# A change to a kernel

A Trainium2 kernel in Tile. Each change is traced through the code before it is run; then its result is given, and at the end why.

## The inputs

From the reference program:

~~~python
D_MODEL = 2048
BATCH = 1
SEQ = 256
DEPTH = 1
MEM_LEN = 256
HEAD_DIM = 128
CONV_WIDTH = D_MODEL // 2
ATTN_WIDTH = D_MODEL - CONV_WIDTH
N_ATTN_HEADS = ATTN_WIDTH // HEAD_DIM
CONV_KERNEL = 31
MOBA_BLOCK = 256
MOBA_TOPK = 3
MOBA_Q_CHUNK = 16
N_XATTN_HEADS = 4
XATTN_HEAD_DIM = 128
XATTN_WIDTH = N_XATTN_HEADS * XATTN_HEAD_DIM
D_FF = 5632
ROPE_THETA = 10000.0
RMS_EPS = 1e-6
LN_EPS = 1e-5
FFN_RES_SCALE = 0.5
IN_PROJ_WIDTH = 2 * CONV_WIDTH + 3 * ATTN_WIDTH
NEG_INF = -1e30
kernel_name = 'hybrid_conformer_moba_macaron_layer'
_drawn_inputs = setup_inputs
def setup_inputs(seed: int = 0) -> dict:
    key = jax.random.key(seed)
    ks = jax.random.split(key, 26)
    L = DEPTH
    def w(k, shape, fan_in):
        return jax.random.normal(k, shape, jnp.float32) * (fan_in ** -0.5)
    def gain(k, n):
        return 1.0 + 0.05 * jax.random.normal(k, (L, n), jnp.float32)
    def small(k, shape):
        return 0.02 * jax.random.normal(k, shape, jnp.float32)
    return {
        'x': jax.random.normal(ks[0], (BATCH, SEQ, D_MODEL), jnp.float32),
        'mem': jax.random.normal(ks[1], (BATCH, MEM_LEN, D_MODEL), jnp.float32),
        'ffn1_pre_g': gain(ks[2], D_MODEL),
        'ffn1_w_gu': w(ks[3], (L, D_MODEL, 2 * D_FF), D_MODEL),
        'ffn1_w_down': w(ks[4], (L, D_FF, D_MODEL), D_FF),
        'ffn1_post_g': gain(ks[5], D_MODEL),
        'mix_pre_g': gain(ks[6], D_MODEL),
        'w_in': w(ks[7], (L, D_MODEL, IN_PROJ_WIDTH), D_MODEL),
        'conv_w_dw': w(ks[8], (L, CONV_KERNEL, CONV_WIDTH), CONV_KERNEL),
        'conv_b_dw': small(ks[9], (L, CONV_WIDTH)),
        'conv_ln_g': gain(ks[10], CONV_WIDTH),
        'conv_ln_b': small(ks[11], (L, CONV_WIDTH)),
        'w_out': w(ks[12], (L, CONV_WIDTH + ATTN_WIDTH, D_MODEL), CONV_WIDTH + ATTN_WIDTH),
        'mix_post_g': gain(ks[13], D_MODEL),
        'xattn_pre_g': gain(ks[14], D_MODEL),
        'mem_g': gain(ks[15], D_MODEL),
        'xattn_w_q': w(ks[16], (L, D_MODEL, XATTN_WIDTH), D_MODEL),
        'xattn_w_kv': w(ks[17], (L, D_MODEL, 2 * XATTN_WIDTH), D_MODEL),
        'xattn_w_o': w(ks[18], (L, XATTN_WIDTH, D_MODEL), XATTN_WIDTH),
        'xattn_post_g': gain(ks[19], D_MODEL),
        'ffn2_pre_g': gain(ks[20], D_MODEL),
        'ffn2_w_gu': w(ks[21], (L, D_MODEL, 2 * D_FF), D_MODEL),
        'ffn2_w_down': w(ks[22], (L, D_FF, D_MODEL), D_FF),
        'ffn2_post_g': gain(ks[23], D_MODEL),
    }
def setup_inputs(seed=0):
    import zlib
    import numpy as np
    out = dict(_drawn_inputs(seed))
    spreads = {}
    factors = {'conv_ln_b': 4.165, 'ffn2_pre_g': 2.994, 'ffn2_post_g': 4.301}
    for name, (base, spread) in spreads.items():
        noise = np.random.default_rng([zlib.crc32(name.encode()), seed]).standard_normal(out[name].shape)
        drawn = base * np.exp(spread * noise) if base else spread * noise
        out[name] = __import__('jax').numpy.asarray(drawn.astype(out[name].dtype))
    for name, factor in factors.items():
        out[name] = (out[name] * factor).astype(out[name].dtype)
    return out
~~~

## The kernel

This version passes the check below. Parts that the changes do not touch are left out, as marked.

~~~python
from collections import deque
from contextlib import ExitStack
import concourse.bass as bass
import concourse.tile as tile
from concourse import mybir
from concourse._compat import with_exitstack
F32 = mybir.dt.float32
F32R = mybir.dt.float32r
AF = mybir.ActivationFunctionType
ALU = mybir.AluOpType
AX = mybir.AxisListType
P = 128
S = 256
D = 2048
KT = D // P
DFF = 5632
NG = DFF // 512
KF = DFF // P
TAPS = 31
HEADS = 8
XH = 4
RMS_EPS = 1e-6
LN_EPS = 1e-5
SCALE = 128.0 ** -0.5
RAW, HI, LO, TMP = 4, 4, 3, 2
STEP_DVE, STEP_ACT, STEP_POOL = 1.2, 1.3, 2.4
TAIL = 3
KV_AT1 = [36, 37, 38, 39]
KV_AT2 = [6, 7, 8, 9]
M_COS, M_SIN, M_MASK, M_W = 0, 256, 512, 896
M_PROD = M_W + 8 * TAPS
S_G1, S_GM, S_GX, S_GMEM, S_G2 = 0, 16, 32, 48, 64
S_CW, S_CB, S_LG, S_LB = 80, 80 + 8 * TAPS, 88 + 8 * TAPS, 96 + 8 * TAPS
S_W = 104 + 8 * TAPS
class Background:
    def __init__(self):
        self.main = deque()
        self.dve = deque()
        self.pool = deque()
        self.credit = [0.0, 0.0, 0.0]
    def add(self, fn, dve=0.0, act=0.0, pool=0.0):
        self.main.append((fn, dve, act, pool))
    def cut(self):
        self.main.append(None)
    def urgent(self, pieces):
        for fn, dve, act in reversed(pieces):
            self.main.appendleft(None)
            self.main.appendleft((fn, dve, act, 0.0))
    def spend(self, dve, act, pool):
        for n, c in enumerate((dve, act, pool)):
            self.credit[n] -= c
    def step(self):
        self.credit = [min(c + d, d) for c, d in zip(self.credit, (STEP_DVE, STEP_ACT, STEP_POOL))]
        while self.main:
            p = self.main.popleft()
            if p is None:
                break
            p[0]()
            self.spend(*p[1:])
        while self.dve and self.credit[0] > 0:
            self.dve.popleft()()
            self.spend(0.4, 0.0, 0.0)
        while self.pool and self.credit[1] > 0 and self.credit[2] > 0:
            self.pool.popleft()()
            self.spend(0.0, 0.4, 0.7)
    def flush(self):
        while self.main:
            p = self.main.popleft()
            if p is not None:
                p[0]()
    def flush_taps(self):
        while self.dve or self.pool:
            for q in (self.dve, self.pool):
                if q:
                    q.popleft()()
class Weights:
    def __init__(self, nc, pool, chunk, sm):
        self.nc, self.pool, self.chunk, self.sm = nc, pool, chunk, sm
        self.entries = []
        self.raw, self.hi, self.lo = {}, {}, {}
        self.n_raw = self.n_hi = self.n_lo = self.pos = 0
        self.marks = []
        self.limit = None
    def add(self, src, gains=None, key=None):
        self.entries.append((src, gains, key))
    def load(self, upto):
        while self.n_raw < min(upto + 1, len(self.entries)):
            t = self.pool.tile([P, 1024], F32, name="raw", bufs=RAW)
            src = self.entries[self.n_raw][0]
            for c in (slice(0, 512), slice(512, 1024)) if self.n_raw == 0 else (slice(0, 1024),):
                self.nc.sync.dma_start(t[:, c], src[:, c])
            self.raw[self.n_raw] = t
            self.n_raw += 1
    def parts(self, i):
        gains = self.entries[i][1]
        if gains is None:
            return [(slice(0, 1024), None)]
        n = 1024 // len(gains)
        return [(slice(e * n, (e + 1) * n), self.sm[:, g:g + 1]) for e, g in enumerate(gains)]
    def split_hi(self, upto):
        while self.n_hi < min(upto + 1, len(self.entries)):
            i = self.n_hi
            self.load(i)
            key = self.entries[i][2]
            if key is not None:
                c = self.chunk().rearrange("p a b c -> p (a b c)")
                self.hi[key] = c[:, 0:1024]
                self.lo[key] = c[:, 1024:2048]
            else:
                key = i
                self.hi[key] = self.pool.tile([P, 1024], F32R, name="hi", bufs=HI)
            for c, g in self.parts(i):
                if g is None:
                    self.nc.scalar.activation(self.hi[key][:, c], self.raw[i][:, c], AF.Copy)
                else:
                    self.nc.scalar.activation(self.hi[key][:, c], self.raw[i][:, c], AF.Copy, scale=g)
            self.n_hi += 1
    def split_lo(self, upto):
        while self.n_lo < min(upto + 1, len(self.entries)):
            i = self.n_lo
            self.split_hi(i)
            key = self.entries[i][2]
            if key is None:
                key = i
                self.lo[key] = self.pool.tile([P, 1024], F32R, name="lo", bufs=LO)
            raw = self.raw.pop(i)
            for c, g in self.parts(i):
                h = self.hi[key][:, c].bitcast(F32)
                if g is None:
                    self.nc.vector.tensor_tensor(self.lo[key][:, c], raw[:, c], h, ALU.subtract)
                else:
                    self.nc.vector.scalar_tensor_tensor(self.lo[key][:, c], raw[:, c], g, h,
                                                        ALU.mult, ALU.subtract)
            self.n_lo += 1
    def ahead(self, hi=None, lo=None):
        i = self.pos
        hi = HI - 1 if hi is None else hi
        lo = LO - 1 if lo is None else lo
        top = len(self.entries) if self.limit is None else self.limit
        self.split_hi(min(i + hi, top + HI - TAIL))
        self.split_lo(min(i + lo, top))
        self.load(self.n_lo - 1 + RAW)
    def mark(self):
        self.marks.append(len(self.entries) - 1)
    def take(self):
        while self.entries[self.pos][2] is not None:
            self.pos += 1
        i = self.pos
        self.split_lo(i)
        self.pos += 1
        return self.hi.pop(i), self.lo.pop(i)
    def held(self, key):
        return self.hi.pop(key), self.lo.pop(key)
@with_exitstack
def layer_kernel(ctx: ExitStack, tc: tile.TileContext, x, mem, eye, consts, smalls, post_g,
                 f1_gu, f1_down, w_in, w_out, x_q, x_k, x_v, x_o, f2_gu, f2_down, out):
    nc = tc.nc
    cp = ctx.enter_context(tc.tile_pool(name="cp", bufs=1))
    wp = ctx.enter_context(tc.tile_pool(name="wp", bufs=3))
    ap = ctx.enter_context(tc.tile_pool(name="ap", bufs=1))
    pp = ctx.enter_context(tc.tile_pool(name="pp", bufs=8, space=bass.MemoryType.PSUM))
    ctx.enter_context(tc.manual_schedule())
    bg = Background()
    def bank():
        return pp.tile([P, 512], F32, name="ps")
    def tmp():
        return ap.tile([P, 512], F32, name="tmp", bufs=TMP)
    def chunk(dt=F32R):
        if dt == F32R:
            return ap.tile([P, 4, 2, 256], F32R, tag="chunk", bufs=15, name="ck")
        return ap.tile([P, 2048], F32, tag="chunk", bufs=15, name="cf")
    def scal(n=1):
        return ap.tile([P, n], F32, name=f"scal{n}", bufs=10)
    def two(v):
        return v.rearrange("p (a b) -> p a b", a=2)
    def bc2(rb):
        return rb[:, None, :].to_broadcast([P, 2, 256])
    h = cp.tile([P, 2, D], F32, name="h")
    ident = cp.tile([P, P], F32, name="ident")
    nc.scalar.dma_start(ident, eye)
    sm = cp.tile([P, S_W], F32, name="sm")
    nc.scalar.dma_start(sm[:, 0:S_CW], smalls[:, 0:S_CW])
    warm = cp.tile([P, 1], F32, name="warm")
    nc.vector.memset(warm, 1.0)
    nc.scalar.activation(warm, warm, AF.Silu)
    ones = cp.tile([P, P], F32, name="ones")
    nc.vector.memset(ones, 1.0)
    eps = cp.tile([P, 2], F32, name="eps")
    nc.vector.memset(eps[:, 0:1], RMS_EPS)
    nc.vector.memset(eps[:, 1:2], LN_EPS)
    W = Weights(nc, wp, chunk, sm)
    def add_ffn(gu, down, gain, extra):
        for g in range(NG):
            for k in range(KT):
                W.add(gu[g, k], [gain + k] * (2 if len(W.entries) == 0 else 1))
        for hf in range(2):
            for k in range(KF):
                W.add(down[hf, k])
                extra(hf, k)
        W.mark()
    def kv_extra(half, hf, k, at):
        if hf == 1 and k in at:
            u = at.index(k)
            W.add(x_k[half, u], [S_GMEM + 4 * u + e for e in range(4)], ("k", half, u))
    add_ffn(f1_gu, f1_down, S_G1, lambda hf, k: kv_extra(0, hf, k, KV_AT1))
    for n in range(32):
        u = 2 * (n % 8)
        W.add(w_in[n // 16, n % 16], [S_GM + u, S_GM + u + 1])
    for g in (3, 2, 4):
        for k in range(KT):
            W.add(w_in[g, k], [S_GM + k])
    for hf in range(2):
        for k in range(KT):
            W.add(w_out[hf, k])
            kv_extra(1, hf, k, KV_AT2)
    W.mark()
    for u in range(8):
        W.add(x_q[u], [S_GX + 2 * u, S_GX + 2 * u + 1])
    for u in range(8):
        W.add(x_v[u // 4, u % 4], [S_GMEM + 4 * (u % 4) + e for e in range(4)])
        if u >= 2:
            W.add(x_o[(u - 2) // 4, (u - 2) % 4], None, ("o", u - 2))
    for u in (6, 7):
        W.add(x_o[u // 4, u % 4], None, ("o", u))
    add_ffn(f2_gu, f2_down, S_G2, lambda hf, k: None)
    def step(mm, k):
        W.ahead()
        hi, lo = W.take()
        mm(k, hi, lo)
        bg.step()
    def rsqrt_of(ssq, n, eps_col, scale):
        s1 = ssq
        if n > 1:
            s1 = scal()
            nc.vector.reduce_sum(s1, ssq, axis=AX.X)
        s2 = scal()
        nc.scalar.activation(s2, s1, AF.Sqrt, bias=eps[:, eps_col:eps_col + 1], scale=scale)
        r = scal()
        nc.vector.reciprocal(r, s2)
        return r
    def transposes(src):
        ps = bank()
        for i in range(4):
            nc.tensor.transpose(ps[:, i * P:(i + 1) * P], src[:, i * P:(i + 1) * P], ident)
        return ps.rearrange("p (k s) -> p k s", k=4)
    def square_sum(src, dst):
        junk = tmp()
        nc.scalar.activation(junk[:, :src.shape[-1]], src, AF.Square, accum_out=dst)
    def make_hi(hi, src):
        nc.scalar.activation(hi, src, AF.Copy)
    def make_lo(lo, src, hi):
        nc.vector.tensor_tensor(lo, src, hi.bitcast(F32), ALU.subtract)
    class Rows:
        def __init__(self, src):
            self.src = src
            self.xT = [None] * 4
            self.ps = {}
            self.ssq = [scal(4) for _ in range(2)]
        def tr(self, t, c):
            if self.xT[c] is None:
                self.xT[c] = chunk()
            self.ps[t, c] = transposes(self.src(t, c))
        def part(self, t, c, e):
            return self.xT[c][:, :, e, t * P:(t + 1) * P]
        def hi(self, t, c):
            make_hi(self.part(t, c, 0), self.ps[t, c])
        def lo(self, t, c):
            make_lo(self.part(t, c, 1), self.ps.pop((t, c)), self.part(t, c, 0))
        def sq(self, t, c):
            square_sum(self.src(t, c), self.ssq[t][:, c:c + 1])
        def rstd(self):
            self.rs = [rsqrt_of(self.ssq[t], 4, 0, 1.0 / D) for t in range(2)]
        def diag(self):
            self.dg = tmp()[:, 0:256]
            for t in range(2):
                nc.vector.tensor_scalar(self.dg[:, t * P:(t + 1) * P], ident, self.rs[t], None, ALU.mult)
        def bcast(self):
            ps = bank()
            nc.tensor.matmul(ps[:, :256], ones, self.dg, start=True, stop=True)
            self.rb = ap.tile([P, 256], F32, name="rb", bufs=2)
            nc.scalar.copy(self.rb, ps[:, :256])
        def x(self, k):
            return self.xT[k // 4][:, k % 4]
        def queue_chunk(self, c, before=None):
            for t in range(2):
                if before is not None:
                    bg.add(lambda t=t: before(t, c), dve=0.66)
                bg.add(lambda t=t: self.tr(t, c))
            bg.cut()
            for t in range(2):
                bg.add(lambda t=t: self.hi(t, c), act=0.5)
                bg.add(lambda t=t: self.lo(t, c), dve=0.6)
            bg.cut()
        def queue_sq(self, c):
            for t in range(2):
                bg.add(lambda t=t: self.sq(t, c), act=0.6)
        def queue_norm(self, done=0):
            for c in range(done, 4):
                self.queue_sq(c)
                bg.cut()
            bg.add(self.rstd, dve=0.4, act=0.4)
            bg.add(self.diag, dve=0.4)
            bg.cut()
            bg.add(self.bcast, act=0.4)
            bg.cut()
    def h_rows(t, c):
        return h[:, t, c * 512:(c + 1) * 512]
    def proj_T(regions, first, last, hi, lo, xk, parts_first=False):
        if parts_first:
            for e in range(2):
                for j, (ps, o) in enumerate(regions):
                    nc.tensor.matmul(ps[:, o:o + 256], hi[:, j * P:(j + 1) * P], xk[:, e, :],
                                     start=first and o == 0 and e == 0, stop=False, skip_group_check=True)
            for j, (ps, o) in enumerate(regions):
                nc.tensor.matmul(ps[:, o:o + 256], lo[:, j * P:(j + 1) * P], xk[:, 0, :],
                                 start=False, stop=last, skip_group_check=True)
            return
        for j, (ps, o) in enumerate(regions):
            w = hi[:, j * P:(j + 1) * P]
            nc.tensor.matmul(ps[:, o:o + 256], w, xk[:, 0, :], start=first and o == 0, stop=False,
                             skip_group_check=True)
            nc.tensor.matmul(ps[:, o:o + 256], w, xk[:, 1, :], start=False, stop=False,
                             skip_group_check=True)
        for j, (ps, o) in enumerate(regions):
            nc.tensor.matmul(ps[:, o:o + 256], lo[:, j * P:(j + 1) * P], xk[:, 0, :],
                             start=False, stop=last, skip_group_check=True)
    def proj(pss, first, last, hi, lo, xk, t, n0=0):
        xh = xk[:, 0, t * P:(t + 1) * P]
        xl = xk[:, 1, t * P:(t + 1) * P]
        cols = [slice((n0 + n) * 512, (n0 + n + 1) * 512) for n in range(len(pss))]
        for ps, c in zip(pss, cols):
            nc.tensor.matmul(ps, xh, hi[:, c], start=first, stop=False)
        for ps, c in zip(pss, cols):
            nc.tensor.matmul(ps, xl, hi[:, c], start=False, stop=False)
        for ps, c in zip(pss, cols):
            nc.tensor.matmul(ps, xh, lo[:, c], start=False, stop=last)
    def regions_of(pss):
        return [(b, o) for b in pss for o in (0, 256)]
    class Post:
        def __init__(self, row, factor):
            self.gb = chunk(F32)
            nc.scalar.dma_start(self.gb, bass.AP(tensor=post_g.tensor, offset=post_g.offset + row * D,
                                                 ap=[[0, P], [1, D]]))
            self.factor = factor
            self.ssq = [scal(4) for _ in range(2)]
            self.fg = [None, None]
            self.rs = [None, None]
        def cols(self, t, c):
            if self.fg[c // 2] is None:
                self.fg[c // 2] = ap.tile([P, 2, 1024], F32, tag="fg", bufs=2, name="fg")
            return self.fg[c // 2][:, t, (c % 2) * 512:(c % 2 + 1) * 512]
        def gain(self, t, c, ps):
            nc.vector.tensor_tensor(self.cols(t, c), ps, self.gb[:, c * 512:(c + 1) * 512], ALU.mult)
        def square(self, t, c, ps):
            square_sum(ps, self.ssq[t][:, c:c + 1])
        def early(self, t):
            s1 = scal()
            nc.vector.reduce_sum(s1, self.ssq[t][:, 0:3], axis=AX.X)
            self.bias = scal()
            nc.vector.tensor_scalar(self.bias, s1, self.factor / D, self.factor * RMS_EPS, ALU.mult, ALU.add)
        def rstd(self, t):
            s2 = scal()
            nc.scalar.activation(s2, self.ssq[t][:, 3:4], AF.Sqrt, bias=self.bias, scale=self.factor / D)
            self.rs[t] = scal()
            nc.vector.reciprocal(self.rs[t], s2)
        def update(self, t, c):
            nc.vector.scalar_tensor_tensor(h_rows(t, c), self.cols(t, c), self.rs[t], h_rows(t, c),
                                           ALU.mult, ALU.add)
    def down(nk, lhs, post, hook=None, tail=TAIL, keep=False):
        for hf in range(2):
            pss = [[bank() for _ in range(2)] for _ in range(2)]
            held = []
            def mm(k, hi, lo):
                if hf == 1 and k >= nk - tail:
                    held.append((k, hi, lo))
                    return
                for t in range(2):
                    proj(pss[t], k == 0, k == nk - 1, hi, lo, lhs(k), t)
# ... lines 379 to 396 left out
        W.limit = None
# ... lines 398 to 405 left out
        return pss[1]
    def boundary(post, last, rows, fillers):
        fillers = deque(fillers)
        def fill():
            if fillers:
                fillers.popleft()()
# ... lines 412 to 440 left out
        queue_rest(post, rows)
    def queue_rest(post, rows, early=False):
        for c in (2, 3):
            if not early:
# ... lines 445 to 450 left out
            bg.add(lambda c=c: rows.lo(0, c), dve=0.6)
            bg.add(lambda c=c: rows.tr(1, c))
            bg.cut()
            bg.add(lambda c=c: rows.hi(1, c), act=0.5)
            bg.add(lambda c=c: rows.lo(1, c), dve=0.6)
        rows.queue_sq(2)
        bg.cut()
        rows.queue_norm(3)
    def warm_sqrt():
        nc.scalar.activation(scal(), eps[:, 0:1], AF.Sqrt)
    def queue_gate(G, U, rows, hi_, lo_):
        box = []
        def gate():
            box.append(tmp())
            nc.vector.tensor_tensor(two(box[0]), two(G), bc2(rows.rb), ALU.mult)
            nc.scalar.activation(box[0], box[0], AF.Silu)
        def product():
            s = box[0]
            nc.vector.tensor_tensor(s, U, s, ALU.mult)
            nc.vector.tensor_tensor(two(s), two(s), bc2(rows.rb), ALU.mult)
            make_hi(hi_, two(s))
        bg.add(gate, dve=0.6, act=0.5)
        bg.cut()
        bg.add(product, dve=1.2, act=0.5)
        bg.cut()
        bg.add(lambda: make_lo(lo_, two(box[0]), hi_), dve=0.6)
    def gate_up(rows):
        hT = []
        for g in range(NG):
            G = [bank() for _ in range(2)]
            U = [bank() for _ in range(2)]
            def mm(k, hi, lo):
                proj_T(regions_of(G + U), k == 0, k == KT - 1, hi, lo, rows.x(k), g == 0 and k == 0)
            for k in range(KT):
                step(mm, k)
            ck = chunk()
            hT.append(ck)
            for i in range(2):
                queue_gate(G[i], U[i], rows, ck[:, 2 * i:2 * i + 2, 0, :], ck[:, 2 * i:2 * i + 2, 1, :])
            bg.cut()
        return hT
    def softmax(srcs, dsts, d):
        nm, ss, r = scal(2), scal(2), scal(2)
        def peak():
            for t in range(2):
                nc.vector.reduce_max(nm[:, t:t + 1], srcs[t], axis=AX.X, negate=True)
            for t in range(2):
                nc.scalar.activation(dsts[t], srcs[t], AF.Exp, bias=nm[:, t:t + 1], accum_out=ss[:, t:t + 1])
        def scale():
            nc.vector.reciprocal(r, ss)
            for t in range(2):
                nc.vector.tensor_scalar(dsts[t], dsts[t], r[:, t:t + 1], None, ALU.mult)
        return peak, scale
    mem_rows = []
    def mem_prep():
        raws = [chunk(F32) for _ in range(2)]
        for t in range(2):
            nc.scalar.dma_start(raws[t], mem[t * P:(t + 1) * P, :])
        m = Rows(lambda t, c: raws[t][:, c * 512:(c + 1) * 512])
        mem_rows.append(m)
        for _ in range(3):
            bg.cut()
        for c in range(4):
            m.queue_chunk(c)
        m.queue_norm()
    kT = [ap.tile([P, 2, 256], F32, name="kT0"), None]
    def kv_k(half):
        box = []
        def piece(u):
            if u == 0:
                box.append(bank())
            ps = box[0]
            hi, lo = W.held(("k", half, u))
            for e in range(4):
                k = 4 * u + e
                proj_T([(ps, 0), (ps, 256)], k == 0, k == KT - 1, hi[:, e * 256:], lo[:, e * 256:],
                       mem_rows[0].x(k))
            if u == 3:
                nc.vector.tensor_tensor(kT[half], two(ps), bc2(mem_rows[0].rb), ALU.mult)
        return [lambda u=u: piece(u) for u in range(4)]
    rows = Rows(h_rows)
    for c in range(4):
        for t in range(2):
            nc.sync.dma_start(h_rows(t, c), x[t * P:(t + 1) * P, c * 512:(c + 1) * 512])
        W.load(c)
    nc.scalar.dma_start(sm[:, S_CW:S_W], smalls[:, S_CW:S_W])
    for t in range(2):
        rows.tr(t, 0)
    rows.hi(0, 0)
    nc.vector.tensor_copy(rows.part(1, 0, 0), rows.ps[1, 0])
    for t in range(2):
        rows.lo(t, 0)
    for c in range(1, 4):
        rows.queue_chunk(c)
    rows.queue_norm()
    def ffn1_hook(hf, k):
        if hf == 1 and k == 8:
            mem_prep()
    hT = gate_up(rows)
    post = Post(0, 4.0)
    last = down(KF, lambda k: hT[k // 4][:, k % 4], post, ffn1_hook)
    rows = Rows(h_rows)
    boundary(post, last, rows, kv_k(0))
    mx = chunk(F32)
    nc.scalar.dma_start(mx[:, 0:M_W], consts)
    cosr = mx[:, M_COS:M_COS + 256]
    sinr = mx[:, M_SIN:M_SIN + 256]
    mask = mx[:, M_MASK:M_MASK + 384]
    whalf = mx[:, M_W:M_W + 8 * TAPS]
    def tables():
        nc.vector.tensor_tensor(cosr, cosr, rows.rb, ALU.mult)
        nc.vector.tensor_tensor(sinr, sinr, rows.rb, ALU.mult)
        nc.vector.tensor_scalar(whalf, sm[:, S_CW:S_CW + 8 * TAPS], 0.5, None, ALU.mult)
    bg.add(tables, dve=1.0)
    bg.cut()
    yv = ap.tile([P, 2048], F32, tag="fg", bufs=2, name="yv").rearrange("p (c s) -> p c s", c=8)
    cv = ap.tile([P, 2048], F32, tag="fg", bufs=2, name="cv").rearrange("p (c s) -> p c s", c=8)
# ... lines 568 to 584 left out
    def in_group():
        pss = [bank() for _ in range(4)]
        def mm(k, hi, lo):
            proj_T(regions_of(pss), k == 0, k == KT - 1, hi, lo, rows.x(k))
        for k in range(KT):
            step(mm, k)
        return pss
    def glu_group(q):
        pss = [bank() for _ in range(2)]
        def mm(u, hi, lo):
            for e in range(2):
                k = 2 * u + e
                proj_T(regions_of(pss), k == 0, k == KT - 1, hi[:, e * 512:], lo[:, e * 512:], rows.x(k))
        for u in range(8):
            step(mm, u)
        box = []
        def gate():
            box.append(tmp())
            nc.vector.tensor_tensor(two(box[0]), two(pss[1]), bc2(rows.rb), ALU.mult)
            nc.scalar.activation(box[0], box[0], AF.Tanh, scale=0.5)
        def product():
            nc.vector.scalar_tensor_tensor(box[0], box[0], 1.0, pss[0], ALU.add, ALU.mult)
            nc.gpsimd.tensor_tensor(yv[:, 2 * q:2 * q + 2, :], two(box[0]), bc2(rows.rb), ALU.mult)
            for s in range(TAPS):
                bg.dve.append(lambda s=s: tap_dve(2 * q, s))
                bg.pool.append(lambda s=s: tap_pool(2 * q + 1, s))
        bg.add(gate, dve=0.6, act=0.5)
        bg.cut()
        bg.add(product, dve=0.7, pool=1.2)
        bg.cut()
    def queue_rope(pss, dst, on_dve):
        for n, i in enumerate((0, 2, 1, 3)):
            sw = [None]
            def swap(i=i, sw=sw):
                sw[0] = tmp()
                nc.scalar.copy(sw[0][0:64], pss[i][64:128])
                nc.scalar.copy(sw[0][64:128], pss[i][0:64])
            def turn(i=i, sw=sw):
                d = dst[:, i * 512:(i + 1) * 512]
                nc.vector.tensor_tensor(two(d), two(pss[i]), bc2(cosr), ALU.mult)
                nc.gpsimd.tensor_tensor(two(sw[0]), two(sw[0]), bc2(sinr), ALU.mult)
                (nc.vector if on_dve else nc.gpsimd).tensor_tensor(d, d, sw[0], ALU.add)
# ... lines 627 to 633 left out
    def attn_stages(hh):
# ... lines 635 to 647 left out
        def soft():
            pr = att[0][:, o:o + 384]
            nc.vector.scalar_tensor_tensor(pr, st["s"][:, 0:384], SCALE, mask, ALU.mult, ALU.add)
            st["p"] = [pr[:, 0:P], pr[:, P:384]]
            st["sm"] = softmax(st["p"], st["p"], None)
            st["sm"][0]()
        def scale():
            st["sm"][1]()
        def turn():
# ... lines 657 to 682 left out
    def queue_ln():
# ... lines 684 to 688 left out
        def sums():
            nc.gpsimd.tensor_tensor(two(acc), cv[:, 0:2, :], cv[:, 2:4, :], ALU.add)
            for i in (4, 6):
                nc.gpsimd.tensor_tensor(two(acc), two(acc), cv[:, i:i + 2, :], ALU.add)
        def means():
            st["m"] = mps = bank()
            for e in range(2):
                nc.tensor.matmul(mps[:, :256], ones, acc[:, e * 256:(e + 1) * 256], start=e == 0, stop=e == 1)
            nc.vector.tensor_scalar(mean, mps[:, :256], 1.0 / 1024, None, ALU.mult)
# ... lines 698 to 704 left out
        def squares():
            st["v"] = bank()
            for e in range(2):
                nc.tensor.matmul(st["v"][:, :256], ones, acc[:, e * 256:(e + 1) * 256], start=e == 0, stop=e == 1)
        def spread():
            nc.scalar.activation(sd, st["v"][:, :256], AF.Sqrt, bias=eps[:, 1:2], scale=1.0 / 1024)
            nc.vector.reciprocal(rv, sd)
        def act(i):
            cc = cv[:, 2 * i:2 * i + 2, :]
            nc.vector.tensor_tensor(cc, cc, bc2(rv), ALU.mult)
# ... lines 715 to 719 left out
        bg.add(sums, pool=3.7)
# ... lines 721 to 723 left out
        bg.add(means, dve=0.3)
# ... lines 725 to 731 left out
        bg.add(spread, dve=1.7, act=0.4)
# ... lines 733 to 736 left out
    def split_conv():
        def first():
            cT[0:2] = [chunk(), chunk()]
        def hi(i):
            c = slice(2 * (i % 2), 2 * (i % 2) + 2)
            make_hi(cT[i // 2][:, c, 0, :], cv[:, 2 * i:2 * i + 2, :])
        def lo(i):
            c = slice(2 * (i % 2), 2 * (i % 2) + 2)
            make_lo(cT[i // 2][:, c, 1, :], cv[:, 2 * i:2 * i + 2, :], cT[i // 2][:, c, 0, :])
# ... lines 746 to 752 left out
    pss = in_group()
# ... lines 754 to 756 left out
    def mm_v(k, hi, lo):
        for t in range(2):
            proj(vps[t], k == 0, k == KT - 1, hi, lo, rows.x(k), t)
# ... lines 760 to 767 left out
    def v_rows(t):
        for n in range(2):
            nc.vector.tensor_scalar(vm[:, t, n * 512:(n + 1) * 512], vps[t][n], rows.rs[t], None, ALU.mult)
    bg.urgent([(lambda t=t: v_rows(t), 1.2, 0.0) for t in range(2)])
    queue_heads(range(4))
    for _ in range(2):
        bg.cut()
    split_conv()
    pss = in_group()
# ... lines 777 to 781 left out
    post = Post(1, 1.0)
    last = down(KT, lambda k: cT[k // 4][:, k % 4], post)
    rows = Rows(h_rows)
# ... lines 785 to 789 left out
    def mm_q(u, hi, lo):
        for e in range(2):
            k = 2 * u + e
            proj_T(regions_of(qps), k == 0, k == KT - 1, hi[:, e * 512:], lo[:, e * 512:], rows.x(k))
# ... lines 794 to 802 left out
    def x_scores(hh):
        q = qx[:, hh * 256:(hh + 1) * 256]
        stx[hh] = sps = bank()
        for t in range(2):
            nc.tensor.matmul(sps[:, t * 256:(t + 1) * 256], q[:, t * P:(t + 1) * P], kT[hh // 2][:, hh % 2, :],
                             start=True, stop=True)
    def x_soft(hh):
        pr = [px[:, hh * 512 + t * 256:hh * 512 + (t + 1) * 256] for t in range(2)]
        stx["f", hh] = softmax([stx[hh][:, t * 256:(t + 1) * 256] for t in range(2)], pr, None)
        stx["p", hh] = pr
        stx["f", hh][0]()
    def x_turn(hh):
        tv = two(bank())
        for t in range(2):
            for kt in range(2):
                nc.tensor.transpose(tv[:, kt, t * P:(t + 1) * P], stx["p", hh][t][:, kt * P:(kt + 1) * P], ident)
        nc.scalar.copy(two(pxT[:, hh * 512:(hh + 1) * 512]), tv)
# ... lines 820 to 841 left out
    def v_out(c):
        for t in range(2):
            nc.vector.tensor_scalar(vx[:, c, t], vps[c][:, t * 256:(t + 1) * 256], mem_rows[0].rs[t], None,
                                    ALU.mult)
# ... lines 846 to 853 left out
    post = Post(2, 1.0)
    def x_values(hh):
        o_ = bank()
        for t in range(2):
            nc.tensor.matmul(o_[:, :256], vx[:, hh // 2, t, (hh % 2) * P:(hh % 2 + 1) * P],
                             pxT[:, hh * 512 + t * 256:hh * 512 + (t + 1) * 256], start=t == 0, stop=t == 1)
        make_hi(oT[:, hh, 0, :], o_[:, :256])
        make_lo(oT[:, hh, 1, :], o_[:, :256], oT[:, hh, 0, :])
# ... lines 862 to 866 left out
    for hf in range(2):
# ... lines 868 to 870 left out
    rows = Rows(h_rows)
# ... lines 872 to 907 left out
    hT = gate_up(rows)
    post = Post(3, 4.0)
    first, last = down(KF, lambda k: hT[k // 4][:, k % 4], post, keep=True)
    def store(t, c):
        nc.sync.dma_start(out[0, t * P:(t + 1) * P, c * 512:(c + 1) * 512], h_rows(t, c))
    def update_pool(t, c):
        v = tmp()
        nc.scalar.activation(v, post.cols(t, c), AF.Copy, scale=post.rs[t])
        nc.gpsimd.tensor_tensor(h_rows(t, c), h_rows(t, c), v, ALU.add)
# ... lines 917 to 932 left out
    update_pool(1, 1)
    post.gain(1, 3, last[1])
    post.update(1, 2)
    store(1, 2)
    store(1, 1)
    post.update(1, 3)
    store(1, 3)
def _arrange(i):
    import numpy as np
    def cols(g):
        return np.asarray(g).reshape(-1, P).T
    def gu(w):
        return w.reshape(KT, P, 2, NG, 512).transpose(3, 0, 1, 2, 4).reshape(NG, KT, P, 1024)
    def halves(w, nk):
        return w.reshape(nk, P, 2, 1024).transpose(2, 0, 1, 3)
    def quads(w):
        return w.reshape(4, 4, P, 2, 256).transpose(3, 0, 2, 1, 4).reshape(2, 4, P, 1024)
    def pairs(w):
        return w.reshape(8, 2, P, 512).transpose(0, 2, 1, 3).reshape(8, P, 1024)
    w = {n: np.asarray(a) for n, a in i.items()}
    inv = (1.0 / (10000.0 ** (np.arange(0, 128, 2, dtype=np.float32) / np.float32(128)))).astype(np.float32)
    ang = (np.arange(S, dtype=np.float32)[None, :] * inv[:, None]).astype(np.float32)
    cos, sin = np.cos(ang), np.sin(ang)
    mask = np.zeros((P, 384), np.float32)
    mask[:, 0:P] = mask[:, 256:] = np.where(np.arange(P)[None, :] <= np.arange(P)[:, None], 0.0, -1e30)
    consts = np.concatenate([np.concatenate([cos, cos]),
                             np.concatenate([-sin, sin]), mask], axis=1).astype(np.float32)
    cw = w["conv_w_dw"][0].reshape(TAPS, 8, P).transpose(2, 1, 0).reshape(P, 8 * TAPS)
    smalls = np.concatenate([cols(w["ffn1_pre_g"][0]), cols(w["mix_pre_g"][0]), cols(w["xattn_pre_g"][0]),
                             cols(w["mem_g"][0]), cols(w["ffn2_pre_g"][0]), cw, cols(w["conv_b_dw"][0]),
                             cols(w["conv_ln_g"][0]), cols(w["conv_ln_b"][0])], axis=1)
    post = np.concatenate([w["ffn1_post_g"], w["mix_post_g"], w["xattn_post_g"], w["ffn2_post_g"]], axis=0)
    wi = w["w_in"][0].reshape(KT, P, 5, 1024)
    a, g, q, k, v = (wi[:, :, n] for n in range(5))
    ag = np.stack([a, g]).reshape(2, 8, 2, P, 4, 256).transpose(4, 1, 3, 2, 0, 5).reshape(2, KT, P, 1024)
    w_in = np.stack([ag[0], ag[1], v,
                     np.concatenate([q[..., :512], k[..., :512]], -1),
                     np.concatenate([q[..., 512:], k[..., 512:]], -1)])
    kv = w["xattn_w_kv"][0]
    return [("x", w["x"][0]), ("mem", w["mem"][0]), ("eye", np.eye(P, dtype=np.float32)), ("consts", consts), ("smalls", smalls), ("post_g", post),
            ("f1_gu", gu(w["ffn1_w_gu"][0])), ("f1_down", halves(w["ffn1_w_down"][0], KF)),
            ("w_in", w_in), ("w_out", halves(w["w_out"][0], KT)),
            ("x_q", pairs(w["xattn_w_q"][0])), ("x_k", quads(kv[:, :512])), ("x_v", quads(kv[:, 512:])),
            ("x_o", halves(w["xattn_w_o"][0], XH)),
            ("f2_gu", gu(w["ffn2_w_gu"][0])), ("f2_down", halves(w["ffn2_w_down"][0], KF))]
def kernel(**inputs):
    import numpy as np
    import concourse.bacc as _bacc
    import concourse.tile as _tile
    from concourse import mybir as _mybir
    from concourse.bass_utils import run_bass_kernel_spmd as _run
    nc = _bacc.Bacc("TRN2", target_bir_lowering=False, num_devices=1)
    arrays, args = {}, []
    for name, a in _arrange(inputs):
        a = np.ascontiguousarray(a)
        arrays[f"in_{name}_dram"] = a
        args.append(nc.dram_tensor(f"in_{name}_dram", a.shape, _mybir.dt.from_np(a.dtype),
                                   kind="ExternalInput").ap())
    args.append(nc.dram_tensor("out_0_dram", (1, S, D), F32, kind="ExternalOutput").ap())
# ... lines 992 to 996 left out
~~~

## The check

Each version is built for the chip and then run in the instruction-level simulator with its race detector on. The run must end, and the outputs must be finite and agree with the reference within bounds. A version can fail by a data race, a semaphore race, a deadlock, NaN or inf, wrong values, a read of memory that it has not written, or a refusal by the build. The simulator fills memory that was never written with NaN and refuses most reads of bytes that still belong to an earlier tile. Tile gives a tile its slot at its first write; tiles of one tag take their slots in the order in which the code first writes them, while other ready work may be reordered; a deadlock over slots is found when the kernel is built.

## Change 1, to the kernel above

~~~diff
--- before.py
+++ after.py
@@ -25,6 +25,8 @@
 RAW, HI, LO, TMP = 4, 4, 3, 2
 STEP_DVE, STEP_ACT, STEP_POOL = 1.2, 1.3, 2.4
 TAIL = 3
+X_AT = [0, 1, 3, 5]
+MEM_AT = [20, 22, 24, 26]
 KV_AT1 = [36, 37, 38, 39]
 KV_AT2 = [6, 7, 8, 9]
 M_COS, M_SIN, M_MASK, M_W = 0, 256, 512, 896
@@ -77,43 +79,53 @@
     def __init__(self, nc, pool, chunk, sm):
         self.nc, self.pool, self.chunk, self.sm = nc, pool, chunk, sm
         self.entries = []
-        self.raw, self.hi, self.lo = {}, {}, {}
+        self.raw, self.hi, self.lo, self.chunks = {}, {}, {}, {}
         self.n_raw = self.n_hi = self.n_lo = self.pos = 0
         self.marks = []
         self.limit = None
-    def add(self, src, gains=None, key=None):
-        self.entries.append((src, gains, key))
+    def add(self, src, gains=(None,), key=None, rows=False, loads=1):
+        self.entries.append((src, gains, key, rows, loads))
     def load(self, upto):
         while self.n_raw < min(upto + 1, len(self.entries)):
             t = self.pool.tile([P, 1024], F32, name="raw", bufs=RAW)
-            src = self.entries[self.n_raw][0]
-            for c in (slice(0, 512), slice(512, 1024)) if self.n_raw == 0 else (slice(0, 1024),):
-                self.nc.sync.dma_start(t[:, c], src[:, c])
+            src, loads = self.entries[self.n_raw][0], self.entries[self.n_raw][4]
+            n = 1024 // loads
+            for e in range(loads):
+                self.nc.sync.dma_start(t[:, e * n:(e + 1) * n], src[:, e * n:(e + 1) * n])
             self.raw[self.n_raw] = t
             self.n_raw += 1
-    def parts(self, i):
-        gains = self.entries[i][1]
-        if gains is None:
-            return [(slice(0, 1024), None)]
+    def parts(self, i, whole):
+        _, gains, _, rows, _ = self.entries[i]
+        raw = self.raw[i]
         n = 1024 // len(gains)
-        return [(slice(e * n, (e + 1) * n), self.sm[:, g:g + 1]) for e, g in enumerate(gains)]
+        for e, g in enumerate(gains):
+            src = raw[:, e * n:(e + 1) * n]
+            if rows:
+                m = 4 // len(gains)
+                src = src.rearrange("p (k s) -> p k s", k=m)
+                dst = whole[:, e * m:(e + 1) * m]
+            else:
+                dst = whole[:, e * n:(e + 1) * n]
+            yield src, dst, None if g is None else self.sm[:, g:g + 1]
     def split_hi(self, upto):
         while self.n_hi < min(upto + 1, len(self.entries)):
             i = self.n_hi
             self.load(i)
-            key = self.entries[i][2]
-            if key is not None:
+            _, _, key, rows, _ = self.entries[i]
+            if rows:
+                self.chunks[key] = c = self.chunk()
+                self.hi[key], self.lo[key] = c[:, :, 0, :], c[:, :, 1, :]
+            elif key is not None:
                 c = self.chunk().rearrange("p a b c -> p (a b c)")
-                self.hi[key] = c[:, 0:1024]
-                self.lo[key] = c[:, 1024:2048]
+                self.hi[key], self.lo[key] = c[:, 0:1024], c[:, 1024:2048]
             else:
                 key = i
                 self.hi[key] = self.pool.tile([P, 1024], F32R, name="hi", bufs=HI)
-            for c, g in self.parts(i):
+            for src, dst, g in self.parts(i, self.hi[key]):
                 if g is None:
-                    self.nc.scalar.activation(self.hi[key][:, c], self.raw[i][:, c], AF.Copy)
+                    self.nc.scalar.activation(dst, src, AF.Copy)
                 else:
-                    self.nc.scalar.activation(self.hi[key][:, c], self.raw[i][:, c], AF.Copy, scale=g)
+                    self.nc.scalar.activation(dst, src, AF.Copy, scale=g)
             self.n_hi += 1
     def split_lo(self, upto):
         while self.n_lo < min(upto + 1, len(self.entries)):
@@ -123,14 +135,13 @@
             if key is None:
                 key = i
                 self.lo[key] = self.pool.tile([P, 1024], F32R, name="lo", bufs=LO)
-            raw = self.raw.pop(i)
-            for c, g in self.parts(i):
-                h = self.hi[key][:, c].bitcast(F32)
+            his = self.parts(i, self.hi[key])
+            for (src, dst, g), (_, hi, _) in zip(self.parts(i, self.lo[key]), his):
                 if g is None:
-                    self.nc.vector.tensor_tensor(self.lo[key][:, c], raw[:, c], h, ALU.subtract)
+                    self.nc.vector.tensor_tensor(dst, src, hi.bitcast(F32), ALU.subtract)
                 else:
-                    self.nc.vector.scalar_tensor_tensor(self.lo[key][:, c], raw[:, c], g, h,
-                                                        ALU.mult, ALU.subtract)
+                    self.nc.vector.scalar_tensor_tensor(dst, src, g, hi.bitcast(F32), ALU.mult, ALU.subtract)
+            self.raw.pop(i)
             self.n_lo += 1
     def ahead(self, hi=None, lo=None):
         i = self.pos
@@ -152,7 +163,7 @@
     def held(self, key):
         return self.hi.pop(key), self.lo.pop(key)
 @with_exitstack
-def layer_kernel(ctx: ExitStack, tc: tile.TileContext, x, mem, eye, consts, smalls, post_g,
+def layer_kernel(ctx: ExitStack, tc: tile.TileContext, x, mem, eye, consts, smalls, post_g, xt, memt,
                  f1_gu, f1_down, w_in, w_out, x_q, x_k, x_v, x_o, f2_gu, f2_down, out):
     nc = tc.nc
     cp = ctx.enter_context(tc.tile_pool(name="cp", bufs=1))
@@ -177,9 +188,8 @@
         return rb[:, None, :].to_broadcast([P, 2, 256])
     h = cp.tile([P, 2, D], F32, name="h")
     ident = cp.tile([P, P], F32, name="ident")
-    nc.scalar.dma_start(ident, eye)
     sm = cp.tile([P, S_W], F32, name="sm")
-    nc.scalar.dma_start(sm[:, 0:S_CW], smalls[:, 0:S_CW])
+    nc.sync.dma_start(sm[:, 0:S_CW], smalls[:, 0:S_CW])
     warm = cp.tile([P, 1], F32, name="warm")
     nc.vector.memset(warm, 1.0)
     nc.scalar.activation(warm, warm, AF.Silu)
@@ -190,9 +200,10 @@
     nc.vector.memset(eps[:, 1:2], LN_EPS)
     W = Weights(nc, wp, chunk, sm)
     def add_ffn(gu, down, gain, extra):
-        for g in range(NG):
-            for k in range(KT):
-                W.add(gu[g, k], [gain + k] * (2 if len(W.entries) == 0 else 1))
+        for g in range(2 * NG):
+            for u in range(8):
+                extra(-1, 8 * g + u)
+                W.add(gu[g, u], [gain + 2 * u, gain + 2 * u + 1], loads=2 if len(W.entries) == 1 else 1)
         for hf in range(2):
             for k in range(KF):
                 W.add(down[hf, k])
@@ -202,7 +213,15 @@
         if hf == 1 and k in at:
             u = at.index(k)
             W.add(x_k[half, u], [S_GMEM + 4 * u + e for e in range(4)], ("k", half, u))
-    add_ffn(f1_gu, f1_down, S_G1, lambda hf, k: kv_extra(0, hf, k, KV_AT1))
+    def first_extra(hf, k):
+        kv_extra(0, hf, k, KV_AT1)
+        if hf == -1 and k in X_AT:
+            c = X_AT.index(k)
+            W.add(xt[c], [None] * (2 if c == 0 else 1), ("x", c), True, 2 if c == 0 else 1)
+        if hf == 1 and k in MEM_AT:
+            c = MEM_AT.index(k)
+            W.add(memt[c], key=("m", c), rows=True)
+    add_ffn(f1_gu, f1_down, S_G1, first_extra)
     for n in range(32):
         u = 2 * (n % 8)
         W.add(w_in[n // 16, n % 16], [S_GM + u, S_GM + u + 1])
@@ -219,9 +238,9 @@
     for u in range(8):
         W.add(x_v[u // 4, u % 4], [S_GMEM + 4 * (u % 4) + e for e in range(4)])
         if u >= 2:
-            W.add(x_o[(u - 2) // 4, (u - 2) % 4], None, ("o", u - 2))
+            W.add(x_o[(u - 2) // 4, (u - 2) % 4], key=("o", u - 2))
     for u in (6, 7):
-        W.add(x_o[u // 4, u % 4], None, ("o", u))
+        W.add(x_o[u // 4, u % 4], key=("o", u))
     add_ffn(f2_gu, f2_down, S_G2, lambda hf, k: None)
     def step(mm, k):
         W.ahead()
@@ -251,8 +270,9 @@
     def make_lo(lo, src, hi):
         nc.vector.tensor_tensor(lo, src, hi.bitcast(F32), ALU.subtract)
     class Rows:
-        def __init__(self, src):
+        def __init__(self, src, key=None):
             self.src = src
+            self.key = key
             self.xT = [None] * 4
             self.ps = {}
             self.ssq = [scal(4) for _ in range(2)]
@@ -280,17 +300,9 @@
             self.rb = ap.tile([P, 256], F32, name="rb", bufs=2)
             nc.scalar.copy(self.rb, ps[:, :256])
         def x(self, k):
+            if self.key is not None:
+                return W.chunks[self.key, k // 4][:, k % 4]
             return self.xT[k // 4][:, k % 4]
-        def queue_chunk(self, c, before=None):
-            for t in range(2):
-                if before is not None:
-                    bg.add(lambda t=t: before(t, c), dve=0.66)
-                bg.add(lambda t=t: self.tr(t, c))
-            bg.cut()
-            for t in range(2):
-                bg.add(lambda t=t: self.hi(t, c), act=0.5)
-                bg.add(lambda t=t: self.lo(t, c), dve=0.6)
-            bg.cut()
         def queue_sq(self, c):
             for t in range(2):
                 bg.add(lambda t=t: self.sq(t, c), act=0.6)
@@ -306,21 +318,12 @@
     def h_rows(t, c):
         return h[:, t, c * 512:(c + 1) * 512]
     def proj_T(regions, first, last, hi, lo, xk, parts_first=False):
-        if parts_first:
-            for e in range(2):
-                for j, (ps, o) in enumerate(regions):
-                    nc.tensor.matmul(ps[:, o:o + 256], hi[:, j * P:(j + 1) * P], xk[:, e, :],
-                                     start=first and o == 0 and e == 0, stop=False, skip_group_check=True)
-            for j, (ps, o) in enumerate(regions):
-                nc.tensor.matmul(ps[:, o:o + 256], lo[:, j * P:(j + 1) * P], xk[:, 0, :],
-                                 start=False, stop=last, skip_group_check=True)
-            return
-        for j, (ps, o) in enumerate(regions):
-            w = hi[:, j * P:(j + 1) * P]
-            nc.tensor.matmul(ps[:, o:o + 256], w, xk[:, 0, :], start=first and o == 0, stop=False,
-                             skip_group_check=True)
-            nc.tensor.matmul(ps[:, o:o + 256], w, xk[:, 1, :], start=False, stop=False,
-                             skip_group_check=True)
+        order = [(f, r) for f in range(2) for r in enumerate(regions)]
+        if not parts_first:
+            order = [(f, r) for r in enumerate(regions) for f in range(2)]
+        for f, (j, (ps, o)) in order:
+            nc.tensor.matmul(ps[:, o:o + 256], hi[:, j * P:(j + 1) * P], xk[:, f, :],
+                             start=first and o == 0 and f == 0, stop=False, skip_group_check=True)
         for j, (ps, o) in enumerate(regions):
             nc.tensor.matmul(ps[:, o:o + 256], lo[:, j * P:(j + 1) * P], xk[:, 0, :],
                              start=False, stop=last, skip_group_check=True)
@@ -460,34 +463,58 @@
         nc.scalar.activation(scal(), eps[:, 0:1], AF.Sqrt)
     def queue_gate(G, U, rows, hi_, lo_):
         box = []
+        def add_parts(pss):
+            s = tmp()
+            box.append(s)
+            if len(pss) == 1:
+                nc.scalar.copy(s, pss[0])
+                return
+            for i, ps in enumerate(pss):
+                c = slice(i * 256, (i + 1) * 256)
+                nc.scalar.copy(s[:, c], ps[:, 256:512])
+                nc.vector.tensor_tensor(s[:, c], ps[:, 0:256], s[:, c], ALU.add)
         def gate():
-            box.append(tmp())
-            nc.vector.tensor_tensor(two(box[0]), two(G), bc2(rows.rb), ALU.mult)
+            add_parts(G)
+            nc.vector.tensor_tensor(two(box[0]), two(box[0]), bc2(rows.rb), ALU.mult)
+        def silu():
             nc.scalar.activation(box[0], box[0], AF.Silu)
+            nc.gpsimd.tensor_tensor(two(box[0]), two(box[0]), bc2(rows.rb), ALU.mult)
         def product():
-            s = box[0]
-            nc.vector.tensor_tensor(s, U, s, ALU.mult)
-            nc.vector.tensor_tensor(two(s), two(s), bc2(rows.rb), ALU.mult)
-            make_hi(hi_, two(s))
-        bg.add(gate, dve=0.6, act=0.5)
-        bg.cut()
-        bg.add(product, dve=1.2, act=0.5)
+            nc.vector.tensor_tensor(box[0], box[0], box[1], ALU.mult)
+            make_hi(hi_, two(box[0]))
+        bg.add(gate, dve=1.3, act=0.8)
+        bg.cut()
+        bg.add(silu, act=0.5, pool=1.2)
+        bg.add(lambda: add_parts(U), dve=0.7, act=0.8)
+        bg.cut()
+        bg.add(product, dve=0.6, act=0.5)
         bg.cut()
         bg.add(lambda: make_lo(lo_, two(box[0]), hi_), dve=0.6)
+        bg.cut()
     def gate_up(rows):
         hT = []
-        for g in range(NG):
-            G = [bank() for _ in range(2)]
-            U = [bank() for _ in range(2)]
-            def mm(k, hi, lo):
-                proj_T(regions_of(G + U), k == 0, k == KT - 1, hi, lo, rows.x(k), g == 0 and k == 0)
-            for k in range(KT):
-                step(mm, k)
-            ck = chunk()
-            hT.append(ck)
-            for i in range(2):
-                queue_gate(G[i], U[i], rows, ck[:, 2 * i:2 * i + 2, 0, :], ck[:, 2 * i:2 * i + 2, 1, :])
-            bg.cut()
+        for g in range(2 * NG):
+            few = g < 2
+            pss = [bank() for _ in range(2 if few else 4)]
+            def mm(u, hi, lo):
+                for e in range(2):
+                    k = 2 * u + e
+                    xk = rows.x(k)
+                    if few:
+                        proj_T(regions_of(pss), k == 0, k == KT - 1, hi[:, e * 512:], lo[:, e * 512:], xk, g == k == 0)
+                        continue
+                    ws = [slice(e * 512 + j * P, e * 512 + (j + 1) * P) for j in range(4)]
+                    for ps, w in zip(pss, ws):
+                        nc.tensor.matmul(ps, hi[:, w], xk, start=k == 0, stop=False, skip_group_check=True)
+                    for ps, w in zip(pss, ws):
+                        nc.tensor.matmul(ps[:, 256:512], lo[:, w], xk[:, 0, :], start=False, stop=k == KT - 1,
+                                         skip_group_check=True)
+            for u in range(8):
+                step(mm, u)
+            if g % 2 == 0:
+                hT.append(chunk())
+            c = slice(2 * (g % 2), 2 * (g % 2) + 2)
+            queue_gate(pss[:len(pss) // 2], pss[len(pss) // 2:], rows, hT[-1][:, c, 0, :], hT[-1][:, c, 1, :])
         return hT
     def softmax(srcs, dsts, d):
         nm, ss, r = scal(2), scal(2), scal(2)
@@ -506,12 +533,10 @@
         raws = [chunk(F32) for _ in range(2)]
         for t in range(2):
             nc.scalar.dma_start(raws[t], mem[t * P:(t + 1) * P, :])
-        m = Rows(lambda t, c: raws[t][:, c * 512:(c + 1) * 512])
+        m = Rows(lambda t, c: raws[t][:, c * 512:(c + 1) * 512], "m")
         mem_rows.append(m)
         for _ in range(3):
             bg.cut()
-        for c in range(4):
-            m.queue_chunk(c)
         m.queue_norm()
     kT = [ap.tile([P, 2, 256], F32, name="kT0"), None]
     def kv_k(half):
@@ -528,20 +553,16 @@
             if u == 3:
                 nc.vector.tensor_tensor(kT[half], two(ps), bc2(mem_rows[0].rb), ALU.mult)
         return [lambda u=u: piece(u) for u in range(4)]
-    rows = Rows(h_rows)
+    rows = Rows(h_rows, "x")
+    W.ahead()
+    nc.sync.dma_start(ident, eye)
+    nc.sync.dma_start(sm[:, S_CW:S_W], smalls[:, S_CW:S_W])
     for c in range(4):
         for t in range(2):
-            nc.sync.dma_start(h_rows(t, c), x[t * P:(t + 1) * P, c * 512:(c + 1) * 512])
-        W.load(c)
-    nc.scalar.dma_start(sm[:, S_CW:S_W], smalls[:, S_CW:S_W])
-    for t in range(2):
-        rows.tr(t, 0)
-    rows.hi(0, 0)
-    nc.vector.tensor_copy(rows.part(1, 0, 0), rows.ps[1, 0])
-    for t in range(2):
-        rows.lo(t, 0)
-    for c in range(1, 4):
-        rows.queue_chunk(c)
+            bg.add(lambda t=t, c=c: nc.sync.dma_start(h_rows(t, c), x[t * P:(t + 1) * P, c * 512:(c + 1) * 512]))
+        bg.cut()
+        bg.cut()
+    bg.cut()
     rows.queue_norm()
     def ffn1_hook(hf, k):
         if hf == 1 and k == 8:
@@ -942,7 +963,10 @@
     def cols(g):
         return np.asarray(g).reshape(-1, P).T
     def gu(w):
-        return w.reshape(KT, P, 2, NG, 512).transpose(3, 0, 1, 2, 4).reshape(NG, KT, P, 1024)
+        w = w.reshape(8, 2, P, 2, 2 * NG, 256).transpose(4, 0, 2, 1, 3, 5)
+        return w.reshape(2 * NG, 8, P, 1024)
+    def turned(r):
+        return r.T.reshape(4, 4, P, S).transpose(0, 2, 1, 3).reshape(4, P, 1024)
     def halves(w, nk):
         return w.reshape(nk, P, 2, 1024).transpose(2, 0, 1, 3)
     def quads(w):
@@ -969,7 +993,7 @@
                      np.concatenate([q[..., :512], k[..., :512]], -1),
                      np.concatenate([q[..., 512:], k[..., 512:]], -1)])
     kv = w["xattn_w_kv"][0]
-    return [("x", w["x"][0]), ("mem", w["mem"][0]), ("eye", np.eye(P, dtype=np.float32)), ("consts", consts), ("smalls", smalls), ("post_g", post),
+    return [("x", w["x"][0]), ("mem", w["mem"][0]), ("eye", np.eye(P, dtype=np.float32)), ("consts", consts), ("smalls", smalls), ("post_g", post), ("xt", turned(w["x"][0])), ("memt", turned(w["mem"][0])),
             ("f1_gu", gu(w["ffn1_w_gu"][0])), ("f1_down", halves(w["ffn1_w_down"][0], KF)),
             ("w_in", w_in), ("w_out", halves(w["w_out"][0], KT)),
             ("x_q", pairs(w["xattn_w_q"][0])), ("x_k", quads(kv[:, :512])), ("x_v", quads(kv[:, 512:])),
~~~

### Trace

1. The hunks, in order.
   - Constants: `X_AT`, `MEM_AT` are added.
   - `Weights`: entries become 5-tuples (src, gains, key, rows, loads). `load` makes `loads` DMAs, `parts` becomes a generator, and `split_hi`/`split_lo` may fill tag `chunk` in row layout.
   - `layer_kernel`: arguments `xt`, `memt` are added, and the `sm` and `ident` DMAs move to sync.
   - `add_ffn`: 22 groups of 8 entries carry two k each. `first_extra` inserts x and mem entries.
   - `Rows`: gets `key`; `queue_chunk` goes. `proj_T` is rewritten as one ordered loop.
   - `queue_gate`/`gate_up`: touch PSUM tag `ps`, tag `tmp`, tag `chunk` and one GpSimd multiply.
   - `mem_prep` and the opening: no transposes, and the h loads go through `bg`.
   - Host: `gu`, `turned` and two new arrays.

2. Host layouts. `gu` gives [22, 8, P, e, G/U, 256], so each 512 columns are 256 of G and then 256 of U, and e selects k=2u+e. The gains `[gain+2u, gain+2u+1]` give n=512 each, which matches. `turned`: r.T index c*512+kk*128+p becomes [c, p, kk, s]. Chunk c, column kk is x rows for k=4c+kk, as `x(k)` reads with `W.chunks[self.key, k // 4][:, k % 4]`. The array list puts xt, memt after post_g, as the signature does.

3. Entry order. The first entries are x0, gu0, x1, gu1, gu2, x2, gu3, gu4, x3, gu5. Step u needs chunk u//2: u=2 needs x1 (entry 2, before gu2 at 4), u=4 needs x2 (entry 5, before gu4 at 7), u=6 needs x3 (entry 8). `take` runs `split_lo(i)`, which covers all lower entries. Both halves of each x chunk are therefore written before the matmul reads them. `loads=2 if len(W.entries) == 1` fires for gu0.

4. `parts` for rows. x0 has two gains of None: n=512, m=2, src [P,2,256], dst `whole[:, 2e:2e+2]` [P,2,256]. For one gain m=4 and both sides are [P,4,256]. Is raw popped before the generator reads it? The generator reads `self.raw[i]` at its first next, and `self.raw.pop(i)` now stands after the loop. For ordinary weights hi is popped only in `take`, after `split_lo`.

5. Raw, hi and lo slots. First `ahead` at pos 0: `split_hi(3)` loads raws 0..3 (RAW=4), `split_lo(2)` leaves n_lo=3, and `load(6)` needs slots of raws 0..2, whose lo readers are issued. Hi tiles are entries 1 and 3 only. After take of entry 1, the next `ahead` at pos 2 goes to hi 5. Across a keyed entry i+1: pos i+3 wants hi i+6, and n_lo=i+4 has loaded up to i+7. No tile waits on a later-issued reader.

6. Opening background queue. The x DMA pieces occupy steps 1,3,5,7 with empties at 2,4,6,8,9; squares take 10..13, rstd and diag 14, bcast 15, gate of group 0 step 16. h is loaded before `sq`; `ident` is DMAed before `diag`; `rb` exists at step 16. Group 1 is queued after step 16, so it follows at 20..23, and group 2 at 25..28.

7. PSUM at the start. Groups 0 and 1 take 2 banks each, bcast one. Group 2's first matmul is at step 17: group 0's G bank has had its copy issued at step 16, and bcast's bank its copy at 15. Live are U0 and group 1's two, 3, plus 4 = 7 of 8. Group 3 (step 25) comes after the reads of group 1 at 20, 21: live group 2's 4 plus 4 = 8. A middle group repeats this: the previous group's banks are read in the first two of eight steps. At the last, down's first 4 banks join group 21's 4, total 8.
   - Would strict rotation break the second FFN, where group 1's two banks come after 2+4+1? The old opening wrote 2, 4, 6 and 1 banks before the first gate read, which 8 rotating slots could not hold. Slots must therefore come from the free ones, and transposed banks are free by then.

8. `tmp`, 2 slots. gate writes sG, `add_parts(U)` writes sU, product reads both, `make_lo` reads sG. The added final cut and FIFO order put `make_lo` before the next gate. Squares write and release their junk, and `dg` is read by bcast before gate 0. Two live at most.

9. `chunk`, 15 slots. Group 20 first writes hT[10] while the x chunks are still read: 4+11 = 15, exactly full. No other chunk is live in the first FFN then, since `Post(0)` comes after `gate_up`. Its DMA takes an x slot whose matmuls are issued. Mem entry 0 is split near k=18 of half 1: hT 4..10 are 7, gb 1, then m 4 = 12 at most. Near k=33: hT 3, gb 1, m 4, k 4 = 12, since the raws' only readers are the squares some four to seven steps after the hook. For the second FFN, the earlier chunks' last users on the printed lines precede group 20.

10. Matmul flags. Few-bank groups: region 0 of each bank starts with f==0, and the second region finds cleared bits and overwrites; both orders keep this. Four-bank groups: `matmul(ps, hi[:, w], xk, start=k == 0)` writes all 512 columns, then lo adds to 256:512. The k=0 start covers the bank once. The product hi·xh sits in the first half, hi·xl+lo·xh in the second, and `add_parts` sums them. Columns 0:256 never get a stop, but the Trainium skill's PSUM page says last_mm has no observable effect, and the check is skipped here.
    - Moving operand [P,2,256] is contiguous, 512 elements, against output [P,512]: counts agree and it fits one bank. Whether the builder wants equal rank is not shown.

11. Gate arithmetic. G*rb, silu, *rb on GpSimd (all SBUF), times raw U: equals silu(G·r)·(U·r). The vector add takes one PSUM input and one SBUF, legal by the same skill page. ScalarE's copy of `ps[:, 256:512]` precedes the vector read of that bank through `s`. The next ScalarE copy is in another bank. Group g lands in hT[g//2], columns 2*(g%2)+i, which is f tile 2g+i.

12. Second FFN: chunk 2 is now needed at u=4 and chunk 3 at u=6, half as many steps as before. On the printed part of `queue_rest`, chunk 2's `hi(1,c)`/`lo(1,c)` follow about two cuts and chunk 3's about four, so they issue by steps 3 and 5. `mm_q` takes two k per step on the same class. Lines 445-450 and 872-907 are left out, so the exact count is not closed.
    - `mm_xv` is left out too; whether it reads mem rows through `x(k)` is unseen.

13. Weighing: no fault was reached. The riskiest new access is the 512-column matmul with `xk` as [P,2,256], closed by `start=k == 0` over the whole bank and by `add_parts` summing both halves. Next is the full chunk pool at hT[10], closed by `Post` coming after `gate_up`. The forecast is a pass, with residual doubt over the operand's rank and the unseen lines.

Verdict before the run: it passes the check (chance of passing: 82 in 100).

### Result

The version passed the check.

## Why change 1 passed

A near version deadlocked:

~~~text
DeadlockException: Deadlock detected!
Tile ps_549 (needed by I-550, InstMatmult from kernel.py::299) is waiting for a slot of tag 'ps' (without tag= or offset=, a tile's tag is its name) of pool 'pp' (bufs=8); all of that tag's slots are held by ps_119, ps_120, ps_121, ps_122, ps_346, ps_347, ps_348, ps_349.
Tile raw_593 (needed by I-594, InstDMACopy from kernel.py::94) is waiting for a slot of tag 'raw' (without tag= or offset=, a tile's tag is its name) of pool 'wp' (bufs=4); all of that tag's slots are held by raw_464, raw_492, raw_531, raw_559.
If the tiles on a line above must be live at the same time, raise bufs= for their tag or give some of them another tag.
[cut]
~~~

From that version to this one (the hunks that bear on the fault; 3 others are left out):

~~~diff
--- before.py
+++ after.py
@@ -492,18 +495,16 @@
         hT = []
         for g in range(2 * NG):
-            pss = [bank() for _ in range(4)]
+            few = g < 2
+            pss = [bank() for _ in range(2 if few else 4)]
             def mm(u, hi, lo):
                 for e in range(2):
                     k = 2 * u + e
                     xk = rows.x(k)
+                    if few:
+                        proj_T(regions_of(pss), k == 0, k == KT - 1, hi[:, e * 512:], lo[:, e * 512:], xk, g == k == 0)
+                        continue
                     ws = [slice(e * 512 + j * P, e * 512 + (j + 1) * P) for j in range(4)]
-                    if g == 0 and k == 0:
-                        for f in range(2):
-                            for ps, w in zip(pss, ws):
-                                nc.tensor.matmul(ps[:, f * 256:(f + 1) * 256], hi[:, w], xk[:, f, :], start=f == 0,
-                                                 stop=False, skip_group_check=True)
-                    else:
-                        for ps, w in zip(pss, ws):
-                            nc.tensor.matmul(ps, hi[:, w], xk, start=k == 0, stop=False, skip_group_check=True)
+                    for ps, w in zip(pss, ws):
+                        nc.tensor.matmul(ps, hi[:, w], xk, start=k == 0, stop=False, skip_group_check=True)
                     for ps, w in zip(pss, ws):
                         nc.tensor.matmul(ps[:, 256:512], lo[:, w], xk[:, 0, :], start=False, stop=k == KT - 1,
~~~

The place that decides is PSUM in the first FFN's opening. The first gate is queued only after group 0's eight steps, behind the norm. By the printed cuts, `rstd` and `diag` run at step 14, `bcast` at 15 and group 0's gate at 16. Until then groups 0 and 1 keep every bank that they took, and `bcast` needs one more. `pss = [bank() for _ in range(2 if few else 4)]`, with `few = g < 2`, makes that 2+2+1 = 5 of 8.

The near version had `pss = [bank() for _ in range(4)]`: 4+4 = 8. Its message names the eight holders, ps_119 to ps_122 and ps_346 to ps_349, which match two groups of four. The waiter, ps_549, is an InstMatmult, very likely `bcast`'s. Group 0's banks are released only by its `queue_gate` pieces, which stand behind `bcast` in the same `bg.main`; under `tc.manual_schedule()` each engine issues in the order written, and `bcast`'s ScalarE copy, which waits for its matmul, stands ahead of their copies, so nothing can free a slot. The raw_593 wait is likely a consequence of the same stall.

The deciding rule, that a tile waits while all slots of its tag are held, comes from the message; the order comes from the code. A build deadlock gives no program for a chip.

The trace in hindsight. The forecast was right. Steps 6 and 7 decided it: recounted, `bcast` at 15, gate at 16, 3+4 = 7 banks at group 2 and 4+4 = 8 at group 3 all hold. Step 7 did not write down the moment at which the near version fails, here 2+2+1 = 5 at `bcast`, nor say that four banks per group would leave none; step 13 ranked the 512-column matmul first and never named this bank count. Step 7's second-FFN question was closed by inference from the old opening. Steps 9 and 12 lean in part on left-out lines. The pass settles the operand-rank doubt of step 10 for build and simulator, the chunk fit of step 9, and the left-out timing of step 12 as far as the check goes.

To carry over. When a change halves the steps per group while earlier background work keeps its length, count the PSUM banks held when each queued piece first needs one, up to the piece that frees the oldest group.
